# A change to a kernel

A Trainium2 kernel in raw Bass. Each change is traced through the code before it is run; then its result is given, and at the end why.

## The inputs

From the reference program:

~~~python
D_MODEL = 2048
BATCH = 1
SEQ = 256
DEPTH = 2
MEM_TOKENS = 256
EPS = 1e-6
ROPE_THETA = 10000.0
Q_BLOCK = 128
MLA_HEADS = D_MODEL // 256
QK_NOPE_DIM = 128
QK_ROPE_DIM = 64
QK_HEAD_DIM = QK_NOPE_DIM + QK_ROPE_DIM
V_HEAD_DIM = 128
Q_LORA_RANK = D_MODEL // 4
KV_LORA_RANK = D_MODEL // 8
MLA_WIDTH = MLA_HEADS * V_HEAD_DIM
CONV_WIDTH = D_MODEL // 4
CONV_K = 3
MEM_HEADS = 4
MEM_HEAD_DIM = D_MODEL // 16
MEM_WIDTH = MEM_HEADS * MEM_HEAD_DIM
MIX_WIDTH = MLA_WIDTH + CONV_WIDTH + MEM_WIDTH
IN_SPLITS = (Q_LORA_RANK, KV_LORA_RANK, QK_ROPE_DIM, CONV_WIDTH, CONV_WIDTH, CONV_WIDTH, MEM_WIDTH, MIX_WIDTH)
IN_COLS = Q_LORA_RANK + KV_LORA_RANK + QK_ROPE_DIM + 3 * CONV_WIDTH + MEM_WIDTH + MIX_WIDTH
DEPTH_2 = 1
GRID_W = 64
CTX_LEN = 256
N_MIXERS = 3
N_MOD = 6
MLP_HIDDEN = 4 * D_MODEL
NORM_EPS = 1e-6
FNET_GROUPS = 8
FNET_GROUP_DIM = D_MODEL // FNET_GROUPS
HGRN_EXPAND = 128
HGRN_HEADS = D_MODEL // HGRN_EXPAND
HGRN_DK = HGRN_EXPAND
HGRN_CHUNK = 16
def setup_inputs(seed=0):
    out = dict(first_inputs(seed))
    for name, value in second_inputs(seed + 1).items():
        if name != "x":
            out[name + "_2"] = value
    return out
def setup_inputs(seed=0):
    import zlib
    import numpy as np
    out = dict(_drawn_inputs(seed))
    spreads = {}
    factors = {'q_norm_g': 8.0, 'kv_norm_g': 8.0, 'mem_norm_g': 8.0, 'b_mod_2': 6.4, 'norm_g_2': 4.31}
    for name, (base, spread) in spreads.items():
        noise = np.random.default_rng([zlib.crc32(name.encode()), seed]).standard_normal(out[name].shape)
        drawn = base * np.exp(spread * noise) if base else spread * noise
        out[name] = __import__('jax').numpy.asarray(drawn.astype(out[name].dtype))
    for name, factor in factors.items():
        out[name] = (out[name] * factor).astype(out[name].dtype)
    return out
~~~

## The kernel

This version passes the check below. Parts that the changes do not touch are left out, as marked.

~~~python
from contextlib import ExitStack
import concourse.bass as bass
from concourse import mybir
F32 = mybir.dt.float32
F32R = mybir.dt.float32r
I32 = mybir.dt.int32
BF16 = mybir.dt.bfloat16
ALU = mybir.AluOpType
ACT = mybir.ActivationFunctionType
AX_X = mybir.AxisListType.X
P = 128
D = 2048
SEQ = 256
MT = SEQ // P
KT = D // P
DEPTH = 2
HEADS, NOPE, ROPE, VD = 8, 128, 64, 128
QHEAD = NOPE + ROPE
# ... lines 19 to 24 left out
NMOD = 6
# ... lines 26 to 33 left out
UNITW = 2048
RAW = 4
HIR = 4
AHEAD = 3
GROUPS = (
# ... lines 39 to 46 left out
LU = UNIT_AT[-1]
LH = 2 * LU
H_AT = [2 * u for u in UNIT_AT]
# ... lines 50 to 53 left out
FN_H = DEPTH * LH
ML_H = FN_H + 32
END_H = ML_H + 4 * 64
# ... lines 57 to 68 left out
BY_TOKEN = (FN_H - 8, ML_H - 8, END_H - 8)
def free_after(step):
    late = any(s + 4 <= step < s + 8 for s in BY_TOKEN)
    return step - (2 if late else 1) * HIR + 1
def stage_end(step):
    return min(s + 8 for s in BY_TOKEN if step < s + 8)
GATE_PART = (2, 0, 1, 3)
QK_AT = [59 + 3 * h for h in range(HEADS)] + [84 + 3 * h for h in range(MH)]
NH = HEADS + MH
PT_LAG, PV_LAG = 4, 6
# ... lines 79 to 109 stand in the diff
        return 18 <= s < LH - 1 and s not in M3_BUSY and s - 1 not in M3_BUSY and step < BY_TOKEN[0] - 1
    if step < ML_H:
        return step < BY_TOKEN[1] - 1
    return 37 <= (step - ML_H) % 64 <= 44
def mod_plan():
    units, sums, free = {}, {}, -1
    for step in mod_slots():
# ... lines 117 to 139 left out
def build_program(nc, x, memt, positions, small, w_in, w_uq, w_ukv, w_mk, w_mv, w_o, post_g,
# ... lines 141 to 143 left out
    with ctx:
        origin = nc.sbuf_base + (-nc.sbuf_base) % 64
        def at(name, shape, kb, dt=F32):
            return nc.alloc_sbuf_tensor_at(name, shape, dt, offset=origin + int(kb * 1024))
        def sem(name):
            return ctx.enter_context(nc.semaphore(name))
        H = at("H", [P, 2, KT, SEQ], 0, F32R)
        Y = at("Y", [P, 2, KT, SEQ], 32, F32R)
        Hhi, Hlo, Yhi, Ylo = H[:, 0], H[:, 1], Y[:, 0], Y[:, 1]
        raw = [at(f"raw{i}", [P, UNITW], 64 + 8 * i) for i in range(RAW)]
        wlo = [at(f"wlo{i}", [P, UNITW], 64 + 8 * i, F32R) for i in range(RAW)]
        whi = [at(f"whi{i}", [P, UNITW // 2], 96 + 4 * i, F32R) for i in range(HIR)]
        X = at("X", [P, MT, D], 112)
        A = 128
# ... lines 158 to 169 left out
        xn = at("xn", [P, MT, D], A + 12)
# ... lines 171 to 184 left out
        mrow = at("mrow", [P, SEQ], A + 60)
        pos = at("pos", [P, SEQ], A + 46, I32)
        ang = at("ang", [P, 2, SEQ], A + 47)
# ... lines 188 to 194 stand in the diff
        AB = at("AB", [P, KT, SEQ], 32)
        pq = at("pq", [P, 2, 2, SEQ], 48)
        mix = at("mix", [P, 2, 2, SEQ], 52)
        rowb = at("rowb", [P, D], A + 52)
# ... lines 199 to 205 stand in the diff
        modacc = at("modacc", [P, 1024], A + 73)
        cs = at("cs", [P, MT, 2 * SEQ], A + 32)
        early = [at(f"early{i}", [P, 4, 1024], kb, F32R) for i, kb in enumerate((0, 32, 0))]
        m = A + 77
        ident = at("ident", [P, P], m)
        ones = at("ones", [P, 8], m + 0.5)
        gs = at("gs", [P, G_CONST], m + 0.5625)
        modT = at("modT", [P, NMOD * KT], m + 0.8125)
        ngs = at("ngs", [P, 4 * KT], m + 1.1875)
# ... lines 215 to 217 left out
        A2 = at("A2", [P, KT], m + 1.6875)
        cv = at("cv", [P, 3 * KT], m + 1.75)
        ropev = at("ropev", [P, 2], m + 1.9375)
        sc = at("sc", [P, 96], m + 1.96875)
        SS, MS, RS = 0, 4, 8
        LS, LM, LR = 12, 16, 20
        NM, RSUM, RINV = 24, 28, 32
# ... lines 225 to 230 left out
        acc = [flat_banks[:, 1024 * i:1024 * (i + 1)] for i in range(2)]
# ... lines 232 to 234 left out
        def bank(g):
            return banks[:, g, :]
        raw_in = [sem(f"raw_in{i}") for i in range(RAW)]
        first_in = sem("first_in")
        hi_ready, lo_ready, half_used = sem("hi_ready"), sem("lo_ready"), sem("half_used")
        acc_act, acc_dve = sem("acc_act"), sem("acc_dve")
        ident_in, x_in, small_in, post_in = map(sem, ("ident_in", "x_in", "small_in", "post_in"))
        mem_in = [sem(f"mem_in{i}") for i in range(4)]
        memr_in = [sem(f"memr_in{i}") for i in range(2)]
        vec_in, rope_in, c_in, dft_in = map(sem, ("vec_in", "rope_in", "c_in", "dft_in"))
        ones_set, pow_set = sem("ones_set"), sem("pow_set")
        rope_step, ang_ready, sin_ready, c_exp, cv_step = map(sem, ("rope_step", "ang_ready", "sin_ready", "c_exp", "cv_step"))
        sq_step, pool_step = sem("sq_step"), sem("pool_step")
        mem_sq, mem_add, mem_sum, mem_ss, mem_rstd, mem_rot, mem_T, mem_row, mem_hi, mem_lo = map(sem, (
            "mem_sq", "mem_add", "mem_sum", "mem_ss", "mem_rstd", "mem_rot", "mem_T", "mem_row", "mem_hi", "mem_lo"))
        x_ss, x_rstd, x_xn, x_T, x_hi, x_lo = map(sem, ("x_ss", "x_rstd", "x_xn", "x_T", "x_hi", "x_lo"))
        LN = ("ss", "rstd", "norm", "T", "hi", "lo")
        lat = [{n: sem(f"{w}_{n}") for n in LN} for w in ("q", "kv")]
        kpe_T, swap_in, rope_prod, rope_out, conv_step = map(sem, ("kpe_T", "swap_in", "rope_prod", "rope_out", "conv_step"))
        S_ready, mx_ready, nm_ready, exp_ready, inv_ready, P_ready, PT_done, PT_out, PV_done, o_out = map(sem, (
            "S_ready", "mx_ready", "nm_ready", "exp_ready", "inv_ready", "P_ready", "PT_done", "PT_out", "PV_done", "o_out"))
        g_tanh, y_val, y_hi, y_lo = map(sem, ("g_tanh", "y_val", "y_hi", "y_lo"))
        row_sq, o_ms, o_rstd, x_new, x_ms = map(sem, ("row_sq", "o_ms", "o_rstd", "x_new", "x_ms"))
        mod_in = [sem(f"mod_in{i}") for i in range(MRING)]
        mod_used, mod_T, mod_out = map(sem, ("mod_used", "mod_T", "mod_out"))
        r_ready, r_T, rows_ready, rows_out = map(sem, ("r_ready", "r_T", "rows_ready", "rows_out"))
        row_in = [sem(f"row_in{i}") for i in range(2)]
# ... lines 262 to 269 stand in the diff
            return ap.rearrange("p h n -> p (h n)")
        def load_unit(sp, u, dst, src):
            if u >= RAW:
                sp.wait_ge(half_used, 2 * (u - RAW) + 2)
            sp.dma_start(dst, src).then_inc(raw_in[u % RAW], 16)
        def loaded(step):
            u = step // 2
            return (first_in, 16) if step == 0 else (raw_in[u % RAW], 16 * (u // RAW + 1))
# ... lines 278 to 286 left out
        def split_hi(act, step):
            u, n = step // 2, half_of(step)
            arrived, n_in = loaded(step)
            act.wait_ge(arrived, n_in)
            if step >= HIR:
                act.wait_ge(half_used, free_after(step))
            nc.scalar.activation(hi_part(step, n), raw[u % RAW][:, (step % 2) * n:(step % 2) * n + n],
                                 ACT.Copy).then_inc(hi_ready, 1)
        def split_lo(dve, step):
            u, n = step // 2, half_of(step)
            dve.wait_ge(hi_ready, step + 1)
            part = slice((step % 2) * n, (step % 2) * n + n)
            nc.vector.tensor_tensor(wlo[u % RAW][:, part], raw[u % RAW][:, part],
                                    hi_part(step, n).bitcast(F32), ALU.subtract).then_inc(lo_ready, 1)
        def mm(o, a, b, start, stop):
            return nc.tensor.matmul(o, a, b, start=start, stop=stop, skip_group_check=True)
        def halves(step, width, nk):
            n = nk * width
# ... lines 305 to 314 stand in the diff
                    mm(o, col(hi[:, kk, :]), ah[:, k, :], first and kk == 0 and t % 2 == 0, False)
                    mm(o, col(hi[:, kk, :]), al[:, k, :], False, False)
                    w = mm(o, col(lo[:, kk, :]), ah[:, k, :], False, last and kk == nk - 1)
            return w
        def tm_half(step, ps, act_in, k0, nk, first, last, width, tokens=range(MT)):
            hi, lo = halves(step, width, nk)
            ah, al = act_in
# ... lines 322 to 330 left out
        def pair_half(step, b0, k0, nk, first, last):
            hi, lo = halves(step, 512, nk)
            for kk in range(nk):
                k = k0 + kk
                for t in range(4):
                    cols = slice(t * P, (t + 1) * P)
# ... lines 337 to 339 left out
        def ukv_half(step, ps, k, first, last):
# ... lines 341 to 344 left out
            for t in range(MT):
                o = ps[:, 512 + t * SEQ:512 + (t + 1) * SEQ].rearrange("p (h c) -> p h c", h=2)
                tok = slice(t * P, (t + 1) * P)
                mm(o, kvh[:, k, tok], vcols(hi), first and t == 0, False)
                mm(o, kvh[:, k, tok], vcols(lo), False, False)
                w = mm(o, kvl[:, k, tok], vcols(hi), False, last)
            return w
# ... lines 352 to 358 stand in the diff
        def mod(i):
            return modT[:, i * KT:(i + 1) * KT]
        def ng(i):
            return ngs[:, i * KT:(i + 1) * KT]
        block = ctx.enter_context(nc.Block())
        @block.sync
        def _(sp):
            mem_w = (w_mk, w_mv)
            def load_mods(step):
                for s in (step, step + 1):
                    if s in MOD_AT:
                        j = MOD_AT[s]
                        if j >= MRING:
                            sp.wait_ge(mod_used, j - MRING + 1)
                        k, c = j % KT, j // KT
                        sp.dma_start(modw[j % MRING][:, :], w_mod[k * P:(k + 1) * P, 1024 * c:1024 * (c + 1)]).then_inc(mod_in[j % MRING], 16)
            def load_mem(b):
# ... lines 376 to 383 stand in the diff
                src = {"qlat": (w_in[l], C_Q), "kvlat": (w_in[l], C_KV), "gc": (w_in[l], C_GC), "uq": (w_uq[l], 0),
                       "ukv": (w_ukv[l], 0), "xin": (w_in[l], C_XIN), "gb": (w_in[l], C_GB), "qmem": (w_in[l], C_QM),
                       "gate": (w_in[l], C_GATE), "wo": (w_o[l], 0)}
                for g, (name, kind, width, units, nk) in enumerate(GROUPS):
                    for i in range(units):
                        at_unit = UNIT_AT[g] + i
                        u = l * LU + at_unit
                        if kind == "MEM":
                            if u:
                                load_unit(sp, u, slot(u, nk, width), weight_rows(mem_w[i % 2][l], i // 2 * nk, nk, 0, width))
# ... lines 394 to 399 stand in the diff
                                sp.wait_ge(mem_lo, l * KT + 4 * (b - 1))
                                load_mem(b)
                        else:
                            w, c0 = src[name]
                            if name == "gate":
                                c0 = C_GATE + (GATE_PART[g - G_OF[name]] - (g - G_OF[name])) * width
                            load_unit(sp, u, slot(u, nk, width),
                                      weight_rows(w, i * nk, nk, c0 + (g - G_OF[name]) * width, width))
                        load_mods(2 * u - MOD_LEAD)
                    if g == G_OF["wo"] - 1:
                        sp.wait_ge(o_out, l * NH + NH)
                        sp.wait_ge(conv_step, 12 * l + 12)
                        if l + 1 < DEPTH:
                            sp.dma_start(gs[:, :], small[l + 1]).then_inc(small_in, 16)
                        else:
                            sp.dma_start(cs[:, :, :], dft.rearrange("(t p) n -> p t n", p=P)).then_inc(dft_in, 16)
                        sp.dma_start(post[:, :], post_g[l:l + 1, :].partition_broadcast(P)).then_inc(post_in, 16)
                    if g == G_OF["wo"] + 1 and l + 1 < DEPTH:
                        sp.wait_ge(y_lo, l * 4 + 4)
# ... lines 419 to 476 left out
        def _(act):
            def square(t, n):
                nc.scalar.activation(junk[:, :], X[:, t, :], ACT.Square, scale=D ** -0.5,
                                     accum_out=sc[:, SS + 2 + t:SS + 3 + t]).then_inc(sq_step, 1)
                act.wait_ge(sq_step, n)
            def row_square(tile, n, t):
                q = junk[:, t * 512 + 1024 * (n % 2):(t + 1) * 512 + 1024 * (n % 2)]
                nc.scalar.activation(q, tile, ACT.Square, scale=D ** -0.5,
                                     accum_out=sc[:, PS + PN * t + n:PS + PN * t + n + 1]).then_inc(row_sq, 1)
# ... lines 486 to 488 left out
            def x_squares(stage, t):
                for c in range(2):
                    act.wait_ge(x_new, 2 + 4 * stage + 2 * t + c + 1)
                    nc.scalar.activation(junk[:, 1024 * c:1024 * (c + 1)], X[:, t, 1024 * c:1024 * (c + 1)], ACT.Square, scale=D ** -0.5,
                                         accum_out=sc[:, XP + XN * t + c:XP + XN * t + c + 1]).then_inc(x_part, 1)
                act.wait_ge(x_part, 4 * stage + 2 * t + 2)
            def token_end(stage, t):
                if t == 0:
                    act.wait_ge(token_done, stage + 1)
                else:
# ... lines 499 to 525 stand in the diff
            split_hi(act, 2)
            def write_row(i):
                act.wait_ge(rows_ready, i + 1)
                act.dma_start(scratch[i * KT:(i + 1) * KT, :], rows[i][:, :]).then_inc(rows_out, 16)
            def spread_row(i):
                part = scratch[i * KT:(i + 1) * KT, :]
                act.wait_ge(rows_out, 16 * i + 16)
                act.dma_start(rowb[:, :], part.rearrange("k p -> (k p)").partition_broadcast(P)).then_inc(row_in[i], 16)
            def ended(act, l, g):
# ... lines 535 to 537 left out
                act.wait_ge(half_used, l * LH + H_AT[g + 1])
# ... lines 539 to 586 left out
            def latent_hi(l, w, nt):
                hi = (qlh, kvh)[w]
                for k in range(nt):
# ... lines 590 to 592 left out
                    nc.scalar.activation(hi[:, k, :], latent_tile(w, k), ACT.Copy, scale=gs[:, 2 * KT + r:2 * KT + r + 1]).then_inc(lat[w]["hi"], 1)
            for l in range(DEPTH):
                base = l * LH
                for s in range(LH):
# ... lines 597 to 604 left out
                    if l == 0 and s == 13:
                        act.wait_ge(c_in, 16)
                        nc.scalar.activation(cv[:, KT:2 * KT], cv[:, 0:KT], ACT.Exp, scale=-1.0).then_inc(c_exp, 1)
                    for f in MEM_AT:
                        if s == MEM_AT[f]:
                            round_mem(l, f)
# ... lines 611 to 629 stand in the diff
                            act.wait_ge(nm_ready, l * NH + h + 1)
                            scale = float(QHEAD if h < HEADS else P) ** -0.5
                            for t in range(MT):
                                w = nc.scalar.activation(prob[:, b, t, :], M[b][:, t * SEQ:(t + 1) * SEQ], ACT.Exp, scale=scale,
                                                         bias=sc[:, NM + 2 * b + t:NM + 2 * b + t + 1],
                                                         accum_out=sc[:, RSUM + 2 * b + t:RSUM + 2 * b + t + 1])
                            w.then_inc(exp_ready, 1)
                        if s == QK_AT[h] + PT_LAG:
                            act.wait_ge(PT_done, l * NH + h + 1)
                            nc.scalar.activation(flat(probT[:, :, :]), M[2], ACT.Copy).then_inc(PT_out, 1)
                        if s == QK_AT[h] + PV_LAG:
                            act.wait_ge(PV_done, l * NH + h + 1)
                            nc.scalar.activation(O[:, h if h < HEADS else h + CT, :], M[3][:, 0:SEQ], ACT.Copy).then_inc(o_out, 1)
                    for f in MEM_HEAD:
# ... lines 644 to 651 stand in the diff
                    for w, nt in ((0, QLT), (1, KVT)):
                        if s == LAT_AT[w] + NORM_LAG:
# ... lines 654 to 665 left out
                    if l == DEPTH - 1 and s == GATE_ROW[2]:
                        act.wait_ge(r_T, 1)
                        nc.scalar.activation(rows[0][:, :], M[0][0:KT, 0:P], ACT.Copy).then_inc(rows_ready, 1)
# ... lines 669 to 676 left out
                    for h in range(NH):
                        b = h % 2
                        if s == QK_AT[h] + 1:
                            act.wait_ge(inv_ready, l * NH + h + 1)
                            for t in range(MT):
                                w = nc.scalar.activation(prob[:, b, t, :], prob[:, b, t, :], ACT.Copy,
                                                         scale=sc[:, RINV + 2 * b + t:RINV + 2 * b + t + 1])
# ... lines 684 to 697 left out
            for g in range(KT // 2 + 2):
                if g < KT // 2:
# ... lines 700 to 702 left out
                    nc.scalar.activation(flat(pq[:, g % 2, :, :]), bank(g), ACT.Copy).then_inc(f_pq, 1)
                if g >= 2:
                    act.wait_ge(f_mix, g - 1)
                    nc.scalar.activation(Hhi[:, 2 * g - 4:2 * g - 2, :], mix[:, g % 2, :, :], ACT.Copy).then_inc(f_hi, 1)
            for s in range(32):
                if FN_H + s + AHEAD < ML_H:
                    split_hi(act, FN_H + s + AHEAD)
                if s and s % 8 == 0:
                    n = s // 8 - 1
                    act.wait_ge(half_used, FN_H + s)
                    row_squares([acc[n % 2][:, t * 512:(t + 1) * 512] for t in range(MT)], n)
                    act.wait_ge(row_sq, 2 * (4 * DEPTH + n) + 2)
                    act.sem_inc(acc_act, 1)
            for t in range(MT):
                token_end(1, t)
                row_square(acc[1][:, t * 512:(t + 1) * 512], 3, t)
                if t:
                    split_hi(act, ML_H)
                    split_hi(act, ML_H + 1)
# ... lines 722 to 758 stand in the diff
                        nc.scalar.activation(cross[:, :, :], banks[:, 4 * (j % 2):4 * (j % 2) + 4, SEQ:], ACT.Copy).then_inc(m_cross, 1)
                        act.wait_ge(m_sq, 4 * q + j + 1)
                        nc.scalar.activation(Yhi[:, 4 * j:4 * j + 4, :], sqr[:, :, :], ACT.Copy).then_inc(m_hi, 1)
                    if q == 2 and s == 40:
                        act.wait_ge(r_T, 2)
                        nc.scalar.activation(rows[1][:, :], M[3][0:KT, 0:P], ACT.Copy).then_inc(rows_ready, 1)
# ... lines 765 to 769 left out
            for t in range(MT):
                act.wait_ge(row_out, 4 + t + 1)
                row_square(otok[:, t, 1536:], 3, t)
        @block.vector
        def _(dve):
            def tt(o, a, b, op):
                return nc.vector.tensor_tensor(o, a, b, op)
# ... lines 777 to 819 left out
            def mod_unit(at_step):
# ... lines 821 to 828 left out
                else:
                    dve.wait_ge(mod_used, j)
                    nc.vector.scalar_tensor_tensor(modacc[:, :], modw[j % MRING][:, :], co, modacc[:, :],
                                                   ALU.mult, ALU.add).then_inc(mod_used, 1)
            def mod_added(at_step):
                if at_step - 1 in MOD_SUM:
                    c = MOD_SUM[at_step - 1]
                    dve.wait_ge(mod_T, c + 1)
                    cols = modT[:, 8 * c:8 * c + 8]
                    tt(cols, M[3][:, MODCOL:MODCOL + 8], cols, ALU.add).then_inc(mod_out, 1)
            def mod_step(at_step):
# ... lines 840 to 847 stand in the diff
            split_lo(dve, 2)
            def wo_ended(l, i):
                dve.wait_ge(post_in, 16 * l + 16)
                scaled_rows(acc[acc_of(G_OF["wo"] + i)], post, i, 2 * (4 * l + i)).then_inc(acc_dve, 1)
            def gate_ended(l, i, part_of):
# ... lines 853 to 856 left out
                if part_of == 0:
                    dve.wait_ge(g_tanh, n)
                    nc.vector.scalar_tensor_tensor(flat(gate[:, :, :]), flat(gate[:, :, :]), 1.0, acc[acc_of(g)],
                                                   ALU.add, ALU.mult).then_inc(acc_dve, 1)
# ... lines 861 to 865 left out
                if part_of == 2:
                    dve.wait_ge(y_hi, n)
                    tt(Ylo[:, own, :], gate[:, :, :], Yhi[:, own, :].bitcast(F32), ALU.subtract).then_inc(y_lo, 1)
# ... lines 869 to 917 left out
            for l in range(DEPTH):
                base = l * LH
                for s in range(LH):
# ... lines 921 to 965 left out
                    if l == 0 and s in MSQ_AT:
                        i = MSQ_AT.index(s)
                        if i:
# ... lines 969 to 971 left out
                            tt(flat(msq[:, 0:4, :]), flat(msq[:, 0:4, :]), flat(msq[:, 4 * i:4 * i + 4, :]), ALU.add).then_inc(mem_add, 1)
                        if i == 3:
                            for n, half in ((3, 2), (4, 1)):
                                dve.wait_ge(mem_add, n)
                                tt(flat(msq[:, 0:half, :]), flat(msq[:, 0:half, :]), flat(msq[:, half:2 * half, :]), ALU.add).then_inc(mem_add, 1)
                    if l == 0 and s == MSUM_AT:
                        dve.wait_ge(mem_sum, 1)
                        nc.vector.tensor_scalar(sc[:, SS:SS + 2], M[0][:, 0:2], 1.0 / D, None, ALU.mult).then_inc(mem_ss, 1)
                    if l == 0 and s == MROW_AT - 1:
                        dve.wait_ge(mem_rstd, 1)
                        dve.wait_ge(ident_in, 16)
# ... lines 983 to 985 left out
                    if s == MK_END:
                        dve.wait_ge(half_used, base + s)
                        dve.wait_ge(mem_row, 1)
                        tt(mkT[:, :, :], acc[0].rearrange("p (t n) -> p t n", n=SEQ),
                           mrow[:, :].unsqueeze(1).broadcast_to([P, MH, SEQ]), ALU.mult).then_inc(acc_dve, 1)
                    for t in range(MT):
# ... lines 992 to 999 stand in the diff
                    mod_step(base + s)
                    for w, nt in ((0, QLT), (1, KVT)):
# ... lines 1002 to 1040 left out
            for g in range(KT // 2 + 2):
# ... lines 1042 to 1045 left out
                if g < KT // 2:
# ... lines 1047 to 1053 left out
                    tt(both_out[:, :, SEQ - 1:P:-1], even, odd, ALU.add).then_inc(f_mix, 1)
            for s in range(32):
# ... lines 1056 to 1059 left out
                if s and s % 8 == 0:
# ... lines 1061 to 1063 left out
                    scaled_rows(acc[i % 2], rowb, i, 2 * (4 * DEPTH + i)).then_inc(acc_dve, 1)
            dve.wait_ge(mod_out, 10)
            nc.vector.scalar_tensor_tensor(A2[:, :], mod(4), 1.0, ng(2), ALU.add, ALU.mult)
            dve.wait_ge(acc_dve, DVE0 + 3)
            for t in range(MT):
                token_residual(1, t, acc[1], rowb)
# ... lines 1070 to 1102 stand in the diff
                dve.wait_ge(acc_dve, DVE1 + 12 + j + 1)
                for t in range(MT):
                    c = slice(j * 512, (j + 1) * 512)
                    w = tt(fin[:, t, c], otok[:, t, c], rowb[:, c], ALU.mult)
                w.then_inc(fin_step, 1)
            for q in range(4):
                base = ML_H + 64 * q
                for s in range(65 if q < 3 else 64):
                    if s < 64:
# ... lines 1112 to 1119 stand in the diff
                        dve.wait_ge(mod_out, 12)
                        tt(R[:, KT:], mod(5), ng(3), ALU.mult).then_inc(r_ready, 1)
                    if q == 3 and s in (42, 50, 58):
                        final_gain(s // 8 - 5)
                    if s in (8, 16, 24, 32):
# ... lines 1125 to 1127 left out
                        tt(pre[:, :, :], banks[:, 4 * (j % 2):4 * (j % 2) + 4, 0:SEQ], cross[:, :, :], ALU.add).then_inc(m_pre, 1)
# ... lines 1129 to 1132 left out
                        tt(Ylo[:, 4 * j:4 * j + 4, :], sqr[:, :, :], Yhi[:, 4 * j:4 * j + 4, :].bitcast(F32),
                           ALU.subtract).then_inc(m_lo, 1)
                    if s in (40, 48, 56, 64):
                        j = s // 8 - 5
                        dve.wait_ge(half_used, base + s)
# ... lines 1138 to 1163 left out
        def _(pe):
# ... lines 1165 to 1176 left out
            for l in range(DEPTH):
                base = l * LH
                for s in range(LH if l + 1 < DEPTH else LH - 8):
                    if l == 0 and s == MSUM_AT:
# ... lines 1181 to 1183 left out
                        i.then_inc(mem_sum, 1)
                    if l == 0 and s == MROW_AT:
                        pe.wait_ge(mem_rot, 1)
# ... lines 1187 to 1198 stand in the diff
                                i = nc.tensor.transpose(M[f % 4][:, t * P:(t + 1) * P], xn[:, t, f * P:(f + 1) * P], ident[:, :])
                            i.then_inc(x_T, 1)
                    for w, nt in ((0, QLT), (1, KVT)):
# ... lines 1202 to 1260 left out
                    if l == DEPTH - 1 and s == GATE_ROW[1]:
                        pe.wait_ge(r_ready, 1)
                        pe.wait_ge(o_out, DEPTH * NH)
                        nc.tensor.transpose(M[0][0:KT, 0:P], R[:, 0:KT], ident[:, :]).then_inc(r_T, 1)
# ... lines 1265 to 1271 left out
                    name, kind, width, units, nk = GROUPS[g]
                    first, last = s == H_AT[g], s == H_AT[g + 1] - 1
                    n = nk // 2
                    k0 = (s - H_AT[g]) * n
                    step = base + s
                    if name == "mem":
                        j, v = s // 4, s // 2 % 2
                        if l and s in (0, 2):
# ... lines 1280 to 1285 stand in the diff
                            w = tm_half(step, acc[1], (memh, meml), k0 % 8, n, k0 == 0, k0 + n == KT, width)
                        else:
                            w = fm_half(step, acc[0], (memh, meml), four, k0 % 8, n, k0 == 0, k0 + n == KT, width)
                        w.then_inc(half_used, 1)
                        continue
                    if first and g == 1:
# ... lines 1292 to 1298 left out
                    if name == "qlat":
                        pe.wait_ge(x_lo, l * KT + k0 + n)
# ... lines 1301 to 1358 left out
            for s in range(24):
# ... lines 1360 to 1368 left out
                        pe.wait_ge(acc_act, ACT0 + n - 1)
                        pe.wait_ge(acc_dve, DVE0 + n - 1)
                pe.wait_ge(f_lo, min(s + 1, KT // 2))
# ... lines 1372 to 1403 stand in the diff
                    step = ML_H + 64 * q + s
                    if step in MOD_SUM:
                        pe.wait_ge(m_pre, 4 * q + 4)
                        mod_sums(step)
                    if q == 2 and s == 38:
                        pe.wait_ge(m_pre, 4 * q + 4)
                        pe.wait_ge(r_ready, 2)
                        nc.tensor.transpose(M[3][0:KT, 0:P], R[:, KT:], ident[:, :]).then_inc(r_T, 1)
                    if s % 8 == 0:
# ... lines 1413 to 1422 stand in the diff
                            pe.wait_ge(m_pre, 4 * q + (3 if n < 6 else 4))
                    if q < 2 and n == 7 and s % 8 == 0:
                        sums_read(step)
# ... lines 1426 to 1432 stand in the diff
                    k0 = 2 * (s % 8)
                    if n < 4:
                        w = pair_half(step, 4 * (n % 2), k0, 2, k0 == 0, k0 == 14)
# ... lines 1436 to 1441 stand in the diff
    import numpy as np
    import concourse.bacc as bacc
# ... lines 1444 to 1454 left out
    rope_c = np.stack([np.tile(freq, P // half), sign], axis=1).astype(np.float32)
# ... lines 1456 to 1476 left out
~~~

## The check

Each version is built for the chip and then run in the instruction-level simulator with its race detector on. The run must end, and the outputs must be finite and agree with the reference within bounds. A version can fail by a data race, a semaphore race, a deadlock, NaN or inf, wrong values, a read of memory that it has not written, or a refusal by the build. The simulator fills memory that was never written with NaN and refuses most reads of bytes that still belong to an earlier tile. The race detector takes semaphore waits and drains, with what follows from them, as order. Queue order serves between TensorE's matmuls and transposes, except in the row-tile case below; on another engine it does not order a compute instruction's write after an earlier compute instruction's read, whatever the distance. It also counts as data races, when nothing orders them, two engines on one PSUM bank and 32-partition quadrant, reads included; two matmuls from different row tiles of one tiling mode into one bank and quadrant; and two Pool instructions in which different Q7 cores both read or both write the same 16 partitions, the cores being counted from each operand's start partition. A wait on an engine's compute instruction covers its earlier compute instructions. Most reads of SBUF or PSUM bytes last written under another tensor's name are refused, padding included.

## Change 1, to the kernel above

~~~diff
--- before.py
+++ after.py
@@ -79,31 +79,32 @@
 NORM_LAG, T_LAG, HI_LAG, KPE_LAG = 2, 4, 5, 6
 C_CONV = 2 * KT + QLT + KVT
 G_CONST = C_CONV + 3 * CT + 10
-X_SQ_AT = (5, 2)
-X_N_AT = (7, 5)
-X_T_AT = 9
+X_SQ_AT = (6, 2)
+X_N_AT = (9, 5)
+X_T_AT = (11, 9)
 LAT_AT = (H_AT[G_OF["qlat"] + 1], H_AT[G_OF["kvlat"] + 1])
 MSQ_AT = (0, 1, 2, 3)
-MSUM_AT, MROW_AT = 5, 7
+MSUM_AT, MROW_AT = 5, 8
 MEM_AT = {f: 4 * (f // 4 - 1) + f % 4 // 2 for f in range(4, KT)}
 MEM_HEAD = {f: LH - 10 + 2 * f for f in range(4)}
 MCH = MODCOLS // 1024
 MRING = 3
 MOD_LEAD = 4
 M3_BUSY = {q + PV_LAG for q in QK_AT}
-HEAVY = ({31, 32, 33} | {40, 41, 42, 44, 46, 48} | set(range(64, 69)) | {72}
+HEAVY = ({21, 24, 26, 28, 30, 31, 32, 33, 39, 40, 41, 42, 44, 46, 48, 49, 51, 52, 54, 55, 56, 63} | set(range(64, 69)) | {72, 77, 84}
          | {e + i for e in (88, 96, 104, 112) for i in range(2)} | {120, 128, 136})
 def mod_slots():
     for l in range(DEPTH):
-        for s in range(18, 139):
-            if s not in HEAVY and s % 7 and l * LH + s < BY_TOKEN[0] - 3:
+        for s in range(LH):
+            if (18 <= s < 139 and s not in HEAVY or l and s in (3, 6, 7)) and l * LH + s < BY_TOKEN[0] - 3:
                 yield l * LH + s
     for s in range(1, 22):
         if s % 8:
             yield FN_H + s
     for q in range(2):
-        for s in range(10, 36):
-            yield ML_H + 64 * q + s
+        for s in range(64):
+            if s % 8 in (2, 3, 5, 6) and (q or s > 8):
+                yield ML_H + 64 * q + s
 def may_sum(step):
     if step < FN_H:
         s = step % LH
@@ -188,7 +189,6 @@
         mrot = at("mrot", [P, MT, P], A + 45)
         memx = at("memx", [P, KT, SEQ], 48)
         msq = at("msq", [P, KT, SEQ], 32)
-        xrot = at("xrot", [P, MT, P], A + 4)
         memh = at("memh", [P, 8, SEQ], A + 28, F32R)
         meml = at("meml", [P, 8, SEQ], A + 36, F32R)
         post = at("post", [P, D], A + 44)
@@ -199,7 +199,6 @@
         cross = at("cross", [P, CT, SEQ], A + 4)
         pre = at("pre", [P, CT, SEQ], A + 28)
         sqr = at("sqr", [P, CT, SEQ], A + 32)
-        xs = at("xs", [P, 8, SEQ], 48)
         vtmp = at("vtmp", [P, 4, SEQ], A + 36)
         fin = at("fin", [P, MT, D], A + 36)
         modw = [at(f"modw{i}", [P, 1024], A + 61 + 4 * i) for i in range(MRING)]
@@ -262,8 +261,8 @@
         token_done, row_out, x_part = map(sem, ("token_done", "row_out", "x_part"))
         csx_ready, ab_ps, ab_out, ab_val, f_ps, f_pq, f_mix, f_hi, f_lo = map(sem, (
             "csx_ready", "ab_ps", "ab_out", "ab_val", "f_ps", "f_pq", "f_mix", "f_hi", "f_lo"))
-        x2_out, x2_T, x2_rot, x2_row, x2_rowed, x2_val, x2_hi, x2_lo = map(sem, (
-            "x2_out", "x2_T", "x2_rot", "x2_row", "x2_rowed", "x2_val", "x2_hi", "x2_lo"))
+        x2_xn, x2_T, x2_val, x2_hi, x2_lo = map(sem, ("x2_xn", "x2_T", "x2_val", "x2_hi", "x2_lo"))
+        first_hi, first_lo = sem("first_hi"), sem("first_lo")
         m_cross, m_pre, m_sq, m_hi, m_lo = map(sem, ("m_cross", "m_pre", "m_sq", "m_hi", "m_lo"))
         fin_step, stored = sem("fin_step"), sem("stored")
         def flat(ap):
@@ -305,10 +304,10 @@
             hi = hi_part(step, n).rearrange("p (k n) -> p k n", n=width)
             lo = wlo[step // 2 % RAW][:, (step % 2) * n:(step % 2) * n + n].rearrange("p (k n) -> p k n", n=width)
             return hi, lo
-        def fm_half(step, ps, act_in, cols, k0, nk, first, last, width):
+        def fm_half(step, ps, act_in, cols, k0, nk, first, last, width, only=None):
             hi, lo = halves(step, width, nk)
             ah, al = act_in
-            for kk in range(nk):
+            for kk in only or range(nk):
                 k = k0 + kk
                 for t, col in enumerate(cols):
                     o = ps[:, t * SEQ:(t + 1) * SEQ]
@@ -352,7 +351,7 @@
         def latent_tile(w, k):
             return M[2 * w + k // 2][:, k % 2 * SEQ:(k % 2 + 1) * SEQ]
         def x2_place(f):
-            return bank((f // 2 + 4) % 8)[:, f % 2 * SEQ:(f % 2 + 1) * SEQ]
+            return bank(4 + f // 2 % 4)[:, f % 2 * SEQ:(f % 2 + 1) * SEQ]
         four = [lambda w, t=t: w[:, t * P:(t + 1) * P] for t in range(4)]
         def mem_tile(l, f):
             return memx[:, f, :] if l == 0 else memr[:, f // 4 % 2, f % 4, :]
@@ -376,8 +375,8 @@
                 sp.dma_start(memr[:, b % 2, :, :], memt[4 * b:4 * b + 4].rearrange("k p n -> p k n")).then_inc(memr_in[b % 2], 16)
             def load_memx(b):
                 sp.dma_start(memx[:, 4 * b:4 * b + 4, :], memt[4 * b:4 * b + 4].rearrange("k p n -> p k n")).then_inc(mem_in[b], 16)
-            load_memx(0)
             for i in range(2):
+                sp.dma_start(memx[:, 2 * i:2 * i + 2, :], memt[2 * i:2 * i + 2].rearrange("k p n -> p k n")).then_inc(mem_in[0], 16)
                 sp.dma_start(raw[0][:, 1024 * i:1024 * (i + 1)].rearrange("p (k n) -> p k n", k=2),
                              weight_rows(w_mk[0], 2 * i, 2, 0, 512)).then_inc((first_in, raw_in[0])[i], 16)
             for l in range(DEPTH):
@@ -394,6 +393,13 @@
                             if l == 0 and 1 <= i < 4:
                                 load_memx(i)
                             if l == 0 and i == 3:
+                                sp.dma_start(ident[:, :], consts).then_inc(ident_in, 16)
+                                sp.dma_start(cv[:, 0:KT], cvec).then_inc(c_in, 16)
+                                sp.dma_start(ropev[:, :], rope_c).then_inc(rope_in, 16)
+                                sp.dma_start(pos[:, :], positions.partition_broadcast(P)).then_inc(rope_in, 16)
+                                sp.dma_start(modT[:, :], bmod).then_inc(vec_in, 16)
+                                sp.dma_start(ngs[:, :], ng2).then_inc(vec_in, 16)
+                            if l == 0 and i == 4:
                                 sp.dma_start(X[:, :, :], x.rearrange("(t p) d -> p t d", p=P)).then_inc(x_in, 16)
                             if l and at_unit in (2, 4):
                                 b = at_unit // 2 + 1
@@ -499,27 +505,23 @@
                     act.wait_ge(half_used, BY_TOKEN[stage] + 8)
             def round_mem(l, f):
                 if l == 0:
-                    act.wait_ge(mem_in[f // 4], 16)
+                    act.wait_ge(mem_in[f // 4], 32 if f in (2, 3) else 16)
                 else:
                     act.wait_ge(memr_in[f // 4 % 2], 16 * (f // 8 + 1))
                 if f >= 8:
                     act.wait_ge(half_used, l * LH + 4 * (f // 4 - 2) + 3 + f % 4 // 2)
                 nc.scalar.activation(memh[:, f % 8, :], mem_tile(l, f), ACT.Copy,
                                      scale=gs[:, KT + f:KT + f + 1]).then_inc(mem_hi, 1)
-            act.dma_start(pos[:, :], positions.partition_broadcast(P)).then_inc(rope_in, 16)
             act.dma_start(gs[:, :], small[0]).then_inc(small_in, 16)
-            act.dma_start(ropev[:, :], rope_c).then_inc(rope_in, 16)
-            act.dma_start(ident[:, :], consts).then_inc(ident_in, 16)
-            act.dma_start(cv[:, 0:KT], cvec).then_inc(c_in, 16)
-            act.dma_start(modT[:, :], bmod).then_inc(vec_in, 16)
-            act.dma_start(ngs[:, :], ng2).then_inc(vec_in, 16)
             act.wait_ge(ones_set, 1)
             act.wait_ge(pow_set, 4)
             nc.scalar.activation(junk[:, 0:8], ones[:, :], ACT.Copy)
             act.wait_ge(small_in, 16)
-            for f in range(2):
-                round_mem(0, f)
-            split_hi(act, 0)
+            round_mem(0, 0)
+            act.wait_ge(first_in, 16)
+            nc.scalar.activation(whi[0][:, 0:512], raw[0][:, 0:512], ACT.Copy).then_inc(first_hi, 1)
+            round_mem(0, 1)
+            nc.scalar.activation(whi[0][:, 512:1024], raw[0][:, 512:1024], ACT.Copy).then_inc(hi_ready, 1)
             for f in range(2, 4):
                 round_mem(0, f)
             split_hi(act, 1)
@@ -611,19 +613,20 @@
                     if l == 0 and s in MSQ_AT:
                         b = MSQ_AT.index(s)
                         four_tiles = slice(4 * b, 4 * b + 4)
-                        act.wait_ge(mem_in[b], 16)
+                        act.wait_ge(mem_in[b], 16 if b else 32)
                         nc.scalar.activation(flat(msq[:, four_tiles, :]), flat(memx[:, four_tiles, :]), ACT.Square).then_inc(mem_sq, 1)
                     if l == 0 and s == MROW_AT + 1:
                         act.wait_ge(mem_T, 1)
                         nc.scalar.activation(mrow[:, :], M[1][:, 0:SEQ], ACT.Copy).then_inc(mem_row, 1)
-                    if s == X_SQ_AT[l]:
-                        for t in range(MT):
+                    for t in range(MT):
+                        if s == X_SQ_AT[l] + t:
                             if l == 0:
                                 act.wait_ge(x_in, 16)
                             else:
                                 act.wait_ge(x_new, 2 * l - 1 + t)
                             square(t, 2 * l + t + 1)
-                        act.sem_inc(x_ss, 1)
+                            if t == MT - 1:
+                                act.sem_inc(x_ss, 1)
                     for h in range(NH):
                         b = h % 2
                         if s == QK_AT[h]:
@@ -644,8 +647,8 @@
                         if s == MEM_HEAD[f] and l + 1 < DEPTH:
                             act.wait_ge(small_in, 16 * l + 32)
                             round_mem(l + 1, f)
-                    if X_T_AT <= s < X_T_AT + KT // 2:
-                        for f in (2 * (s - X_T_AT), 2 * (s - X_T_AT) + 1):
+                    if X_T_AT[l] <= s < X_T_AT[l] + KT // 2:
+                        for f in (2 * (s - X_T_AT[l]), 2 * (s - X_T_AT[l]) + 1):
                             act.wait_ge(x_T, l * KT + f + 1)
                             nc.scalar.activation(Hhi[:, f, :], M[f % 4][:, 0:SEQ], ACT.Copy,
                                                  scale=gs[:, f:f + 1]).then_inc(x_hi, 1)
@@ -722,37 +725,34 @@
                 x_squares(1, t)
             act.wait_ge(row_sq, 2 * 4 * (DEPTH + 1))
             act.sem_inc(acc_act, 1)
-            def x2_saved(b):
-                nc.scalar.activation(flat(xs[:, 2 * b:2 * b + 2, :]), bank(b), ACT.Copy).then_inc(x2_out, 1)
-            act.wait_ge(x2_T, 2)
-            x2_saved(0)
-            x2_saved(1)
-            act.wait_ge(x2_row, MT)
-            nc.scalar.activation(mrow[:, :], x2_place(KT - 1), ACT.Copy).then_inc(x2_rowed, 1)
-            act.wait_ge(x2_T, 3)
-            x2_saved(2)
-            act.wait_ge(x2_T, 4)
-            x2_saved(3)
-            def x2_round(f):
-                act.wait_ge(x2_val, f + 1)
-                nc.scalar.activation(Hhi[:, f, :], vtmp[:, f % 4, :], ACT.Identity,
-                                     bias=modT[:, 3 * KT + f:3 * KT + f + 1]).then_inc(x2_hi, 1)
-            for f in range(2):
-                x2_round(f)
-            split_hi(act, ML_H + 2)
-            for f in range(2, 2 * AHEAD):
-                x2_round(f)
+            def x2_value(p):
+                act.wait_ge(x2_T, p + 1)
+                if p >= 2:
+                    act.wait_ge(x2_lo, p - 1)
+                for f in (2 * p, 2 * p + 1):
+                    nc.scalar.activation(vtmp[:, f % 4, :], x2_place(f), ACT.Identity, scale=A2[:, f:f + 1],
+                                         bias=modT[:, 3 * KT + f:3 * KT + f + 1]).then_inc(x2_val, 1)
+            def x2_round(p):
+                act.wait_ge(x2_val, 2 * p + 2)
+                nc.scalar.activation(Hhi[:, 2 * p:2 * p + 2, :], vtmp[:, 2 * p % 4:2 * p % 4 + 2, :], ACT.Copy).then_inc(x2_hi, 1)
+            for p in range(AHEAD):
+                x2_value(p)
+                if p == 1:
+                    split_hi(act, ML_H + 2)
+                x2_round(p)
             def whole_squares(j):
                 act.wait_ge(acc_dve, DVE1 + 12 + j + 1)
                 row_squares([otok[:, t, j * 512:(j + 1) * 512] for t in range(MT)], j)
             for q in range(4):
                 base = ML_H + 64 * q
                 for s in range(64):
+                    more = q == 0 and s + AHEAD < KT // 2
+                    if more:
+                        x2_value(s + AHEAD)
                     if base + s + AHEAD < END_H:
                         split_hi(act, base + s + AHEAD)
-                    if q == 0 and 2 * (s + AHEAD) < KT:
-                        x2_round(2 * (s + AHEAD))
-                        x2_round(2 * (s + AHEAD) + 1)
+                    if more:
+                        x2_round(s + AHEAD)
                     if s in (8, 16, 24, 32):
                         j = s // 8 - 1
                         act.wait_ge(half_used, base + s)
@@ -840,8 +840,11 @@
                 if at_step in MOD_AT:
                     mod_unit(at_step)
             mem_rest(0, 0)
+            dve.wait_ge(first_hi, 1)
+            tt(wlo[0][:, 0:512], raw[0][:, 0:512], whi[0][:, 0:512].bitcast(F32), ALU.subtract).then_inc(first_lo, 1)
             mem_rest(0, 1)
-            split_lo(dve, 0)
+            dve.wait_ge(hi_ready, 1)
+            tt(wlo[0][:, 512:1024], raw[0][:, 512:1024], whi[0][:, 512:1024].bitcast(F32), ALU.subtract).then_inc(lo_ready, 1)
             mem_rest(0, 2)
             mem_rest(0, 3)
             split_lo(dve, 1)
@@ -992,8 +995,8 @@
                         if s == X_N_AT[l] + t:
                             dve.wait_ge(x_rstd, l + 1)
                             nc.vector.tensor_scalar(xn[:, t, :], X[:, t, :], sc[:, RS + 2 + t:RS + 3 + t], None, ALU.mult).then_inc(x_xn, 1)
-                    if X_T_AT <= s < X_T_AT + KT // 2:
-                        for f in (2 * (s - X_T_AT), 2 * (s - X_T_AT) + 1):
+                    if X_T_AT[l] <= s < X_T_AT[l] + KT // 2:
+                        for f in (2 * (s - X_T_AT[l]), 2 * (s - X_T_AT[l]) + 1):
                             dve.wait_ge(x_hi, l * KT + f + 1)
                             nc.vector.scalar_tensor_tensor(Hlo[:, f, :], M[f % 4][:, 0:SEQ], gs[:, f:f + 1],
                                                            Hhi[:, f, :].bitcast(F32), ALU.mult, ALU.subtract).then_inc(x_lo, 1)
@@ -1070,33 +1073,18 @@
                 if t:
                     split_lo(dve, ML_H)
                 token_norm(1, t)
-                nc.vector.tensor_scalar(xrot[:, t, :], ident[:, :], 0.0, sc[:, RS + 2 + t:RS + 3 + t], ALU.mult, ALU.add).then_inc(x2_rot, 1)
+                for c in (slice(0, D // 2), slice(D // 2, D)):
+                    nc.vector.tensor_scalar(xn[:, t, c], X[:, t, c], sc[:, RS + 2 + t:RS + 3 + t], None, ALU.mult).then_inc(x2_xn, 1)
             dve.wait_ge(row_out, 4)
             dve.sem_inc(acc_dve, 1)
-            split_lo(dve, ML_H + 1)
-            dve.wait_ge(x2_rowed, 1)
-            def x2_value(f):
-                if f == 0:
-                    dve.wait_ge(x2_T, 1)
-                if f >= 8:
-                    dve.wait_ge(x2_out, f // 2 - 3)
-                if f >= 4:
-                    dve.wait_ge(x2_lo, f - 3)
-                nc.vector.scalar_tensor_tensor(vtmp[:, f % 4, :], x2_place(f) if f < 8 else xs[:, f - 8, :], A2[:, f:f + 1],
-                                               mrow[:, :], ALU.mult, ALU.mult).then_inc(x2_val, 1)
-            def x2_rest(f):
-                dve.wait_ge(x2_hi, f + 1)
-                nc.vector.scalar_tensor_tensor(Hlo[:, f, :], vtmp[:, f % 4, :], modT[:, 3 * KT + f:3 * KT + f + 1],
-                                               Hhi[:, f, :].bitcast(F32), ALU.add, ALU.subtract).then_inc(x2_lo, 1)
-            def x2_pair(f):
-                x2_value(f)
-                x2_value(f + 1)
-                x2_rest(f)
-                x2_rest(f + 1)
-            for s in range(AHEAD):
-                x2_pair(2 * s)
-                if s == 0:
-                    split_lo(dve, ML_H + 2)
+            def x2_rest(p):
+                dve.wait_ge(x2_hi, p + 1)
+                tt(Hlo[:, 2 * p:2 * p + 2, :], vtmp[:, 2 * p % 4:2 * p % 4 + 2, :], Hhi[:, 2 * p:2 * p + 2, :].bitcast(F32),
+                   ALU.subtract).then_inc(x2_lo, 1)
+            for p in range(AHEAD):
+                x2_rest(p)
+                if p < 2:
+                    split_lo(dve, ML_H + 1 + p)
             def final_gain(j):
                 if j == 0:
                     dve.wait_ge(row_in[1], 16)
@@ -1112,8 +1100,8 @@
                         mod_added(base + s)
                     if s < 64 and base + s + AHEAD < END_H:
                         split_lo(dve, base + s + AHEAD)
-                    if q == 0 and 2 * (s + AHEAD) < KT:
-                        x2_pair(2 * (s + AHEAD))
+                    if q == 0 and s + AHEAD < KT // 2:
+                        x2_rest(s + AHEAD)
                     if s < 64:
                         mod_step(base + s)
                     if q == 2 and s == 2:
@@ -1187,12 +1175,12 @@
                         for t in range(MT):
                             i = nc.tensor.transpose(M[1][:, t * P:(t + 1) * P], mrot[:, t, :], ident[:, :])
                         i.then_inc(mem_T, 1)
-                    if X_T_AT <= s < X_T_AT + KT // 2:
-                        if s == X_T_AT:
+                    if X_T_AT[l] <= s < X_T_AT[l] + KT // 2:
+                        if s == X_T_AT[l]:
                             pe.wait_ge(x_xn, 2 * l + 2)
                             pe.wait_ge(mem_row, 1)
                             sums_read(base + s)
-                        for f in (2 * (s - X_T_AT), 2 * (s - X_T_AT) + 1):
+                        for f in (2 * (s - X_T_AT[l]), 2 * (s - X_T_AT[l]) + 1):
                             if f >= 4:
                                 pe.wait_ge(x_lo, l * KT + f - 3)
                             for t in range(MT):
@@ -1280,6 +1268,14 @@
                             pe.wait_ge(acc_act, act_reads(l - 1, NG - 2 + v))
                             pe.wait_ge(acc_dve, dve_reads(l - 1, NG - 2 + v))
                         k0 = 4 * j + s % 2 * n
+                        if step == 0:
+                            pe.wait_ge(mem_lo, 1)
+                            pe.wait_ge(first_lo, 1)
+                            fm_half(step, acc[0], (memh, meml), four, 0, n, True, False, width, [0])
+                            pe.wait_ge(mem_lo, 2)
+                            pe.wait_ge(lo_ready, 1)
+                            fm_half(step, acc[0], (memh, meml), four, 0, n, False, False, width, [1]).then_inc(half_used, 1)
+                            continue
                         pe.wait_ge(mem_lo, l * KT + k0 + n)
                         pe.wait_ge(lo_ready, step + 1)
                         if v:
@@ -1372,32 +1368,18 @@
                 pe.wait_ge(lo_ready, step + 1)
                 tm_half(step, acc[n % 2], (Hhi, Hlo), 2 * (s % 8), 2, s % 8 == 0, s % 8 == 7, 512).then_inc(half_used, 1)
             def x2_tile(f, t):
-                return nc.tensor.transpose(x2_place(f)[:, t * P:(t + 1) * P], X[:, t, f * P:(f + 1) * P], ident[:, :])
+                return nc.tensor.transpose(x2_place(f)[:, t * P:(t + 1) * P], xn[:, t, f * P:(f + 1) * P], ident[:, :])
             pe.wait_ge(acc_act, ACT0 + 2)
             pe.wait_ge(acc_dve, DVE0 + 2)
             by_token(1, acc[1], (Hhi, Hlo))
             pe.wait_ge(mod_out, 10)
             pe.wait_ge(acc_dve, DVE0 + 3)
-            pe.wait_ge(x_new, 8)
-            for f in range(KT - 1):
-                if f in (12, 14):
-                    pe.wait_ge(row_out, f // 2 - 3)
-                x2_tile(f, 0)
-            def x2_factors(t):
-                pe.wait_ge(x2_rot, t + 1)
-                nc.tensor.transpose(x2_place(KT - 1)[:, t * P:(t + 1) * P], xrot[:, t, :], ident[:, :]).then_inc(x2_row, 1)
-            x2_factors(0)
-            for f in range(KT - 1):
-                if f in (0, 8):
-                    pe.wait_ge(x_new, 9 + f // 8)
-                w = x2_tile(f, 1)
-                if f in (7, 11, 13):
-                    w.then_inc(x2_T, 1)
-            x2_factors(1)
-            pe.wait_ge(x2_rowed, 1)
             for t in range(MT):
-                w = x2_tile(KT - 1, t)
-            w.then_inc(x2_T, 1)
+                pe.wait_ge(x2_xn, 2 * t + 1)
+                for f in range(8):
+                    w = x2_tile(f, t)
+                    if t and f % 2:
+                        w.then_inc(x2_T, 1)
             for q in range(4):
                 for s in range(64 if q < 3 else 56):
                     n = s // 8
@@ -1413,10 +1395,8 @@
                         if n < 2:
                             if q:
                                 pe.wait_ge(acc_dve, DVE1 + 4 * (q - 1) + 2 * n + 2)
-                            elif n == 0:
-                                pe.wait_ge(x2_out, 4)
-                            else:
-                                pe.wait_ge(x2_val, 8)
+                            elif n:
+                                pe.wait_ge(x2_val, KT)
                         elif n < 4:
                             pe.wait_ge(m_pre, 4 * q + n - 1)
                         else:
@@ -1426,7 +1406,7 @@
                     if q == 2 and n == 7 and s % 8 == 0:
                         pe.wait_ge(rows_ready, 2)
                     if q == 0 and n < 1:
-                        pe.wait_ge(x2_lo, 2 * s + 2)
+                        pe.wait_ge(x2_lo, s + 1)
                     if n == 4:
                         pe.wait_ge(m_lo, 4 * q + (s - 32) // 2 + 1)
                     pe.wait_ge(lo_ready, step + 1)
@@ -1436,6 +1416,13 @@
                     else:
                         w = tm_half(step, pair[n - 4], (Yhi, Ylo), k0, 2, k0 == 0, k0 == 14, 512)
                     w.then_inc(half_used, 1)
+                    if q == 0 and s < 4:
+                        pe.wait_ge(x2_xn, 2 * MT)
+                        pe.wait_ge(x2_val, 2 * s + 2)
+                        for f in (8 + 2 * s, 9 + 2 * s):
+                            for t in range(MT):
+                                w = x2_tile(f, t)
+                        w.then_inc(x2_T, 1)
             pe.wait_ge(m_pre, 16)
             by_token(2, pair[3], (Yhi, Ylo))
 def kernel(**inputs):
~~~

### Trace

1. The hunks in order.
 - Constants: X_SQ_AT (6,2), X_N_AT (9,5), X_T_AT per layer (11,9), MROW_AT 8, HEAVY and `mod_slots` reshaped.
 - `xrot`, `xs` removed; semaphores x2_out/x2_rot/x2_row/x2_rowed removed, `x2_xn`, `first_hi`, `first_lo` added.
 - `fm_half` gains `only`; `x2_place` uses banks 4..7.
 - SP: the first memx load becomes two DMAs, both on `mem_in[0]`; six constant DMAs move from ACT to SP.
 - ACT: `round_mem` waits 16 or 32; the step 0 split is halved; squares go one token per step; x2 values move to ACT.
 - DVE: halved split of step 0, `xn` for stage 1, `x2_rest` per pair.
 - PE: step 0 in two k tiles, x2 transposes from `xn`, tiles 8..15 transposed inside q = 0.

2. Constant loads. `ident`, `cv`, `ropev`, `pos`, `modT`, `ngs` are issued on SP at l = 0, i = 3, and X at i = 4. Each keeps its semaphore. `rope_in` and `vec_in` each take two DMAs, as before; most of their waits are not printed. `ident_in` and `c_in` have one DMA each, with waits of 16 visible at MROW_AT-1 and s == 13. Up to i = 3 no `half_used` wait is needed (u < RAW), so these issues cannot block; at i = 4 `load_unit` waits for half_used 2, which needs unit 0 and its inputs.

3. The split memx load. SP now issues, for i = 0: `memx[:, 0:2, :]` with `.then_inc(mem_in[0], 16)`; then raw[0] columns 0:1024 with `first_in`; for i = 1: `memx[:, 2:4, :]` with `.then_inc(mem_in[0], 16)` again; then raw[0] columns 1024:2048 with `raw_in[0]`. No `sp.wait_ge` stands between them. Both `mem_in[0]` DMAs are therefore in flight together.

4. The waits on it. `act.wait_ge(mem_in[f // 4], 32 if f in (2, 3) else 16)`: f = 0 and f = 1 wait for 16, f = 2 and 3 for 32. Question: does 16 identify the first DMA? The total is 32, formed by up to 16 engine increments from each. The Trainium skill, on DMA bandwidth and descriptors, states that engines finish independently, completion is not FIFO per issuing engine, and that two in-flight DMAs on one semaphore let an early wait pass on the later one's increments. Eight from each DMA make 16 while half of tiles 0 and 1 is missing. On that pass `round_mem(0, 0)` reads `memx[:, 0, :]`, bytes the first DMA still writes.

5. Does another order close it? ACT's earlier waits are `ones_set`, `pow_set`, `small_in`: none follows from the memx DMAs. `first_in` comes after `round_mem(0, 0)` and belongs to a different DMA. DVE's `mem_rest(0, 0)` body is not printed, but ACT's read needs its own order. Nothing orders increment two after the wait of 16. The neighbouring code gives the raw[0] halves separate semaphores, `(first_in, raw_in[0])[i]`; memx has no such separation. The finding stands: one wait can be met by different increments.

6. Other waits on mem_in[0]: the square at s = 0 waits 32, the full sum, sound. mem_in[1..3] have one DMA each, sound.

7. Step 0. ACT writes whi[0] 0:512 → first_hi 1, then 512:1024 → hi_ready 1. DVE writes wlo[0] 0:512 after first_hi and 512:1024 after hi_ready, giving first_lo 1 and lo_ready 1. PE waits mem_lo 1 and first_lo 1, runs `[0]` with start at kk = 0; then mem_lo 2, lo_ready 1, runs `[1]` with no start. half_used rises once. Counts match step + 1.

8. Layer 0 schedule. Squares run at s = 6 and 7, x_ss at 7, norm at 9 and 10, transposes at 11. mrow is copied at s = 9 from M[1], and PE waits `mem_row` 1 before x_T. X is awaited by x_in 16. Counts of `square` are 1, 2, then 3, 4, unchanged.

9. x2 transposes. xn half 0 of token t gives x2_xn 2t+1: exactly tiles f = 0..7 that PE reads. x2_T rises at t = 1, f = 1, 3, 5, 7, to 4. Inside q = 0, s = 0..3, tiles 8+2s and 9+2s go to bank 4+s after x2_val 2s+2, the ACT reads of that bank; x2_T becomes 5..8. ACT's x2_value(4) at s = 1 needs x2_T 5, which PE gives after step ML_H, whose inputs (x2_lo 1, lo_ready) are issued earlier. x2_value(7) at s = 4 needs x2_T 8, after PE s = 3, whose split was issued at ACT s = 0. There is no cycle.

10. vtmp. x2_value(p), p >= 2, waits x2_lo p-1, DVE's read of pair p-2 in the same two slots; ACT's own earlier read in `x2_round(p-2)` is implied, since x2_lo p-1 follows x2_hi p-1. This order is closed.

11. Bank release. The wait on x2_out for n = 0 is gone. Banks 2 and 3 hold acc[1], read by ACT's row_square and DVE's token_residual. PE waits x2_xn 3, which follows token 1's residual and norm on DVE; whether residual waits cover ACT's read turns on `token_residual`, not fully printed, though its row factor needs that square. n = 1 writes banks 4..7 after x2_val 16, when all tiles have been read.

12. Weighing. The mem_in[0] wait is the first memx wait the program meets, and it is ambiguous whichever way the DMAs complete; the stale read of memx is its consequence. The rest closes, apart from unprinted parts. The forecast is that the race detector rejects the 16-count wait on `mem_in[0]` as a semaphore race.

Verdict before the run: it fails with a semaphore race (chance of passing: 10 in 100).

### Result

The version failed with a semaphore race.

~~~text
SemaphoreRace: Activation (I-1189) waits for semaphore $114 mem_in0 >= 16, which can be met by SP (I-133) (incremented it to 16) and also by SP (I-135) (incremented it to 32): on hardware the wait may pass after either.
~~~

## Trying a fix

Steps 3 to 5 found this fault: I-1189 is ACT's wait for `mem_in0` at 16, and SP's I-133 and I-135 are the two unseparated `memx` loads. The repair tried here gives tiles 0 and 1 their own semaphore, as `(first_in, raw_in[0])[i]` does for raw[0].

~~~diff
--- before.py
+++ after.py
@@ -264,4 +264,5 @@
         x2_xn, x2_T, x2_val, x2_hi, x2_lo = map(sem, ("x2_xn", "x2_T", "x2_val", "x2_hi", "x2_lo"))
         first_hi, first_lo = sem("first_hi"), sem("first_lo")
+        mem_first = sem("mem_first")
         m_cross, m_pre, m_sq, m_hi, m_lo = map(sem, ("m_cross", "m_pre", "m_sq", "m_hi", "m_lo"))
         fin_step, stored = sem("fin_step"), sem("stored")
@@ -377,5 +378,5 @@
                 sp.dma_start(memx[:, 4 * b:4 * b + 4, :], memt[4 * b:4 * b + 4].rearrange("k p n -> p k n")).then_inc(mem_in[b], 16)
             for i in range(2):
-                sp.dma_start(memx[:, 2 * i:2 * i + 2, :], memt[2 * i:2 * i + 2].rearrange("k p n -> p k n")).then_inc(mem_in[0], 16)
+                sp.dma_start(memx[:, 2 * i:2 * i + 2, :], memt[2 * i:2 * i + 2].rearrange("k p n -> p k n")).then_inc((mem_first, mem_in[0])[i], 16)
                 sp.dma_start(raw[0][:, 1024 * i:1024 * (i + 1)].rearrange("p (k n) -> p k n", k=2),
                              weight_rows(w_mk[0], 2 * i, 2, 0, 512)).then_inc((first_in, raw_in[0])[i], 16)
@@ -506,5 +507,5 @@
             def round_mem(l, f):
                 if l == 0:
-                    act.wait_ge(mem_in[f // 4], 32 if f in (2, 3) else 16)
+                    act.wait_ge(mem_first if f < 2 else mem_in[f // 4], 16)
                 else:
                     act.wait_ge(memr_in[f // 4 % 2], 16 * (f // 8 + 1))
@@ -614,5 +615,5 @@
                         b = MSQ_AT.index(s)
                         four_tiles = slice(4 * b, 4 * b + 4)
-                        act.wait_ge(mem_in[b], 16 if b else 32)
+                        act.wait_ge(mem_in[b], 16)
                         nc.scalar.activation(flat(msq[:, four_tiles, :]), flat(memx[:, four_tiles, :]), ACT.Square).then_inc(mem_sq, 1)
                     if l == 0 and s == MROW_AT + 1:
~~~

Each of the two loads now completes a semaphore of its own, so each wait for 16 names one DMA. The square of tiles 0 to 3 is covered, because ACT has already waited for `mem_first` in `round_mem(0, 0)`. The one added semaphore only restores the printed count before the change. What remains is a hidden second fault, in the moved constant loads, the new modulation slots or the handover of banks after `x2_out` was removed; the traced orders there hold. Chance of passing: 85 in 100.

The patched version passed the check.

The run confirms that one semaphore per half load removes the race; it does not test the moved constant loads or any other hunk alone, and the patched version was not run on a chip. The patch cures the fault, adds no wait and keeps the early start on tiles 0 and 1. It costs one semaphore. No other printed place needs mending; the waits on `rope_in` and `vec_in` are in lines left out.

## Why change 1 failed

The deciding rule is in the Trainium skill on DMA bandwidth and descriptors: when two DMAs in flight share a semaphore, a count below their full sum does not tell which bytes have landed.

Before the change, one `load_memx(0)` brought all four tiles, so its count was the full sum.

A chip could be harmed: `memx[:, 0, :]` may be rounded before it has landed (not run).

The trace in hindsight. Steps 3 to 5 decided it, and they hold. Step 11 left the ACT read of acc[1] resting on `token_residual`, not fully printed; the patched version keeps those lines and passes, which settles that doubt for the check. Step 2 leaned on unprinted `rope_in` and `vec_in` waits, settled likewise. Step 5 did not see the body of `mem_rest`, but did not need it.

To carry over. When one DMA is split in two so that a consumer can start earlier, check that each partial wait has its own semaphore as long as both DMAs can be in flight. A shared one is sound for a wait on the full sum, and for a partial wait where the later DMA's increments are ordered after that wait or after the earlier DMA's increments.
